# A change to a kernel

A Trainium2 kernel in Tile. Each change is traced through the code before it is run; then its result is given, and at the end why.

## The inputs

From the reference program:

~~~python
D_MODEL = 2048
BATCH = 1
SEQ = 512
DEPTH = 1
CHUNK = 64
D_MIX = D_MODEL
D_CONV = D_MIX // 2
CONV_GROUPS = 16
D_RWKV = D_MIX - D_CONV
RWKV_HEAD = 64
N_RWKV_HEADS = D_RWKV // RWKV_HEAD
CONV_WIDTH = 31
D_DECAY_LORA = 64
D_AAA_LORA = 64
D_GATE_LORA = 160
N_GROUPS = 4
EXPERTS_PER_GROUP = 8
N_EXPERTS = N_GROUPS * EXPERTS_PER_GROUP
TOP_K = 2
D_EXPERT = 512
MOE_BLOCK = 128
RMS_EPS = 1e-6
LN_EPS = 1e-5
GN_EPS = 64e-5
D_IN = 2 * D_CONV + 3 * D_RWKV + D_DECAY_LORA + D_AAA_LORA + D_GATE_LORA
D_SHIFT = D_IN - 2 * D_CONV
HEAD_DIM = 64
N_Q_HEADS = D_MODEL // 128
N_KV_HEADS = 4
Q_PER_KV = N_Q_HEADS // N_KV_HEADS
ATTN_W = N_Q_HEADS * HEAD_DIM
KV_W = N_KV_HEADS * HEAD_DIM
WINDOW = 128
BLOCK = 128
SSM_W = D_MODEL // 2
GROUP = 16
N_GROUPS_2 = SSM_W // GROUP
STATE = 64
IN_SIZES = (ATTN_W, KV_W, KV_W, ATTN_W, SSM_W, SSM_W, D_MODEL, D_MODEL)
IN_W = sum(IN_SIZES)
NORM_EPS = 1e-6
_drawn_inputs = setup_inputs
def setup_inputs(seed=0):
    out = dict(first_inputs(seed))
    for name, value in second_inputs(seed + 1).items():
        if name != "x":
            out[name + "_2"] = value
    return out
def setup_inputs(seed=0):
    import zlib
    import numpy as np
    out = dict(_drawn_inputs(seed))
    spreads = {}
    factors = {'conv_ln_b': 3.121,
     'w_lora_up': 4.907,
     'k_k': 3.623,
     'gn_g': 3.386,
     'gn_b': 3.27,
     'router_group_b': 6.141,
     'router_expert_b': 5.189,
     'norm_final': 2.785,
     'norm_w_2': 8.0,
     'q_norm_w_2': 8.0,
     'k_norm_w_2': 8.0,
     'sinks_2': 30.418,
     'A_re_2': 64.0,
     'A_im_2': 64.0,
     'log_dt_2': 64.0,
     'B_re_2': 64.0,
     'B_im_2': 64.0,
     'C_re_2': 64.0,
     'C_im_2': 64.0,
     'b_glu_2': 53.397}
    for name, (base, spread) in spreads.items():
        noise = np.random.default_rng([zlib.crc32(name.encode()), seed]).standard_normal(out[name].shape)
        drawn = base * np.exp(spread * noise) if base else spread * noise
        out[name] = __import__('jax').numpy.asarray(drawn.astype(out[name].dtype))
    for name, factor in factors.items():
        out[name] = (out[name] * factor).astype(out[name].dtype)
    return out
~~~

## The kernel

This version passes the check below. Parts that the changes do not touch are left out, as marked.

~~~python
import math
from contextlib import ExitStack
import numpy as np
import concourse.bass as bass
import concourse.tile as tile
from concourse import mybir
F32 = mybir.dt.float32
F32R = mybir.dt.float32r
BF16 = mybir.dt.bfloat16
I32 = mybir.dt.int32
# ... lines 11 to 17 stand in the diff
T = 512
D = 2048
KT = 16
LC = 4
NCH = T // LC
CONV = ((), (), (0,), (), (2,), (), (4,), ())
FILL = (1, 3, 5, 6, 7)
POOL = (0, 1, 2, 4, 3)
# ... lines 26 to 34 left out
VEC2 = {"q_norm": 0, "k_norm": 1, "b_glu": 2, "D": 18, "g1": 26, "g2": 42, "gg": 58}
# ... lines 36 to 39 left out
def split(nc, x, h, l, eng=None):
    nc.scalar.activation(h, x, AF.Copy)
# ... lines 42 to 47 left out
    def tile(self, *args, **kw):
        self.n += 1
        return self.pools[(self.n - 1) // 2 % len(self.pools)].tile(*args, **kw)
def setup(k):
    nc, tc, ctx = k.nc, k.tc, k.ctx
    c = k.const = ctx.enter_context(tc.tile_pool(name="const", bufs=1))
    k.ident = c.tile([128, 128], F32, name="ident")
    nc.vector.memset(k.ident, 1.0)
    nc.gpsimd.affine_select(k.ident, k.ident, pattern=[[1, 128]], compare_op=OP.is_equal, fill=0.0, base=0,
                            channel_multiplier=-1)
# ... lines 58 to 77 left out
def weights(k, src, kts, m, key="w", eng=None):
    nc = k.nc
    raw = k.wraw.tile([128, kts, m], F32, name=key + "raw")
    k.wload = nc.sync.dma_start(raw, src)
# ... lines 82 to 85 left out
def mm3(nc, ps, ah, al, bh, bl, first, last):
    nc.tensor.matmul(ps, ah, bh, start=first, stop=False)
    nc.tensor.matmul(ps, ah, bl, start=False, stop=False)
    nc.tensor.matmul(ps, al, bh, start=False, stop=last)
def dense(k, src, act, kts, m, chunk=4, key="w", eng=None, fill=None):
# ... lines 91 to 93 left out
    for k0 in range(0, kts, chunk):
        n = min(chunk, kts - k0)
        wh, wl = weights(k, src[:, k0:k0 + n], n, m, key, eng)
# ... lines 97 to 109 left out
def rsqrt(k, pool, x, shape, out=None):
# ... lines 111 to 114 left out
    nc.scalar.activation(t, y, AF.Square)
# ... lines 116 to 120 left out
def token_rstd(k, pool, ssq, n, eps, name):
    nc = k.nc
    m = ssq.shape[1]
    r = pool.tile([128, m], F32, name=name)
    nc.vector.tensor_scalar(r, ssq, 1.0 / n, eps, op0=OP.mult, op1=OP.add)
    nc.gpsimd.tensor_tensor(r, r, k.mhalf[:, 0:m], op=OP.pow)
    return r
def phase_a(k):
# ... lines 129 to 138 left out
    for h in range(2):
        s = slice(h * 64, (h + 1) * 64)
        for i, op in enumerate((OP.is_gt, OP.is_ge)):
            nc.gpsimd.affine_select(upper[s, i], upper[s, i], pattern=[[1, 64]], compare_op=op, fill=0.0, base=0,
                                    channel_multiplier=-1)
# ... lines 144 to 159 left out
    k.psd = keep.enter_context(tc.tile_pool(name="psd", bufs=4, space=PSUM))
    psr = keep.enter_context(tc.tile_pool(name="psr", bufs=4, space=PSUM))
    tmp = keep.enter_context(tc.tile_pool(name="tmp", bufs=2, side=LEFT))
    uctx = ExitStack()
    up = uctx.enter_context(tc.tile_pool(name="u", bufs=1, side=LEFT))
    uh = up.tile([128, KT, T], F32R, name="uh")
    ul = up.tile([128, KT, T], F32R, name="ul")
    pl = [k.psd.tile([128, T], F32, name="pd") for _ in range(2)]
    with ExitStack() as s:
        xp = s.enter_context(tc.tile_pool(name="xin", bufs=4, side=RIGHT))
        acc = xp.tile([128, T], F32, name="acc", bufs=1)
        for i in range(KT):
            xt = xp.tile([128, T], F32, name="xt")
            nc.sync.dma_start(xt, a["xT"][:, i])
            g = vec(k, "norm_mix", i)
            nc.scalar.activation(uh[:, i], xt, AF.Copy, scale=g)
# ... lines 176 to 178 left out
            for ps, (wh, wl) in zip(pl, ws):
                mm3(nc, ps, wh[:, i % 4], wl[:, i % 4], uh[:, i], ul[:, i], i == 0, i == KT - 1)
            if i:
                sq = xp.tile([128, T], F32, name="xsq")
                nc.scalar.activation(sq, xt, AF.Square)
                nc.gpsimd.tensor_add(acc, acc, sq)
            else:
                nc.scalar.activation(acc, xt, AF.Square)
        pr = psr.tile([128, T], F32, name="pr")
        nc.tensor.matmul(pr, k.ones, acc, start=True, stop=True)
        nc.vector.tensor_scalar(acc, pr, 1.0 / D, 1e-6, op0=OP.mult, op1=OP.add)
        rsqrt(k, xp, acc, [128, T], R)
    un = (uh, ul)
    def shifted(ps, mi, x):
        sc = tmp.tile([128, T], F32, name="sg")
        nc.vector.tensor_mul(sc, ps, R)
        nc.scalar.activation(x, sc, AF.Copy, scale=omu[:, mi:mi + 1])
        o = VEC["mu_r"][0] + mi
        nc.vector.scalar_tensor_tensor(x[:, 1:], sc[:, 0:T - 1], k.vec[:, o:o + 1], x[:, 1:], op0=OP.mult,
                                       op1=OP.add)
        return x
    dH = tc.dram_tile([4, 128, 3 * 512], F32, name="dH")
    def w_out(half, held=None):
        mh, ml = mix[half]
        for i, n in enumerate((3, 0, 1, 2) if half else range(4)):
            ns = slice(n * 512, (n + 1) * 512)
# ... lines 205 to 211 stand in the diff
                    ts = slice(t * 128, (t + 1) * 128)
                    mm3(nc, ps[t], mh[:, j, ts], ml[:, j, ts], wh[:, 0], wl[:, 0], j == 0 and ps is not held,
# ... lines 214 to 230 stand in the diff
        sgm = tmp.tile([128, T], F32, name="sg")
        nc.vector.tensor_mul(sgm, pg, R)
        nc.scalar.activation(sgm, sgm, AF.Sigmoid)
        nc.gpsimd.tensor_mul(sgm, sgm, R)
        pv = dense(k, a["w_conv"][p, 0], un, KT, 128)
        ug = cp.tile([128, T + 30], F32, name="ug", bufs=bufs)
        nc.gpsimd.memset(ug[:, 0:30], 0.0)
        nc.vector.tensor_mul(ug[:, 30:], pv, sgm)
        return ug
    def conv_taps(p, ug):
# ... lines 241 to 248 left out
        for j in range(1, 31):
            w = k.vec[:, o + j:o + j + 1]
            if pool:
                pr = cp1.tile([128, T], F32, name="tap")
                nc.scalar.activation(pr, ug[:, j:j + T], AF.Copy, scale=w)
                nc.gpsimd.tensor_add(cv[p], cv[p], pr)
            else:
                nc.vector.scalar_tensor_tensor(cv[p], ug[:, j:j + T], w, cv[p], op0=OP.mult, op1=OP.add)
    def inverse(g):
        with tc.tile_pool(name="inv", bufs=1, side=RIGHT) as ip_:
# ... lines 259 to 268 left out
            def diagonal(src):
                w = LW[0:64]
                nc.scalar.activation(w, src.rearrange("m a b -> m b a"), AF.Copy)
                dT = tc.dram_tile([64, 32, 32], F32, name="dT")
                nc.scalar.dma_start(dT, w)
                for i in range(4):
                    q = slice(i * 16, (i + 1) * 16)
                    nc.scalar.dma_start(dg4[i * 32:(i + 1) * 32, :, i], dT[q].rearrange("g b a -> b g a"))
            def times(x):
                ps = psr.tile([128, 16, 32], F32, name="pr")
# ... lines 279 to 284 left out
            for s in range(31):
                n, m = s + 1, 31 - s
                t = it[:, 0:n * m].rearrange("p (a b) -> p a b", a=n)
                nc.vector.tensor_mul(t, X[:, 0:n, s:s + 1].to_broadcast([128, n, m]),
                                     L[:, s:s + 1, s + 1:].to_broadcast([128, n, m]))
# ... lines 290 to 297 left out
            nc.scalar.activation(ry, ps, AF.Copy)
            ps = times(ry)
            nc.scalar.activation(rx, ps, AF.Copy)
# ... lines 301 to 304 left out
    co = cctx.enter_context(tc.tile_pool(name="convo1", bufs=1, side=RIGHT))
    cp = cp1 = cctx.enter_context(tc.tile_pool(name="conv1", bufs=2, side=RIGHT))
    cv = {}
    rctx = ExitStack()
    rp = rctx.enter_context(tc.tile_pool(name="rw", bufs=2, side=RIGHT))
    r1 = rctx.enter_context(tc.tile_pool(name="r1", bufs=1, side=RIGHT))
    r2 = rctx.enter_context(tc.tile_pool(name="r2", bufs=2, side=RIGHT))
# ... lines 312 to 317 left out
    shifted(pl[0], 24, lo)
    nc.scalar.activation(lo[0:64], lo[0:64], AF.Tanh)
    sq = tmp.tile([128, T], F32, name="sq")
    shifted(pl[1], 25, sq)
    nc.scalar.activation(gd0, sq, AF.Sigmoid)
    sq = tmp.tile([128, T], F32, name="sq")
    shifted(dense(k, a["w_l2"], un, KT, 128), 26, sq)
    nc.scalar.activation(gd1, sq[0:32], AF.Sigmoid)
    dG = tc.dram_tile([8, 128, T], F32, name="dG")
    dY = tc.dram_tile([128, 8, T], F32, name="dYr")
    for p in range(8):
        cs = slice(p * 128, (p + 1) * 128)
# ... lines 330 to 336 left out
        pw = psr.tile([128, T], F32, name="pr")
        nc.tensor.matmul(pw, wa[:, 0], lo, start=True, stop=True)
        sg = r1.tile([128, T], F32, name="sg")
        nc.scalar.activation(sg, pw, AF.Sigmoid, bias=vec(k, "w0", p))
        pa = psr.tile([128, T], F32, name="pr")
# ... lines 342 to 344 left out
        nc.vector.tensor_tensor_scan(sg, resets.rearrange("p c t -> p (c t)"), sg, 0.0, op0=OP.mult, op1=OP.add)
        pt = r1.tile([128, 8, 65], F32, name="pt")
        nc.vector.memset(pt[:, :, 0:1], 1.0)
        nc.scalar.activation(pt[:, :, 1:65], c3(sg), AF.Exp, scale=-EXPC)
        ip = r1.tile([128, T], F32, name="ip")
        nc.scalar.activation(ip, sg, AF.Exp, scale=EXPC)
        nc.scalar.activation(pc[:, p], pt[:, :, 64], AF.Copy)
        kkr = r1.tile([128, T], F32, name="kkr")
        nc.scalar.activation(kkr, kx, AF.Copy, scale=vec(k, "k_k", p))
        sq = r1.tile([128, T], F32, name="sq")
        nc.scalar.activation(sq, kkr, AF.Square)
        pn = psr.tile([128, T], F32, name="pr")
        head_sums(k, pn, sq, r1, "hs")
        nc.vector.tensor_scalar(sq, pn, 1e-24, None, op0=OP.max)
# ... lines 359 to 368 left out
        pb = psr.tile([128, T], F32, name="pr")
# ... lines 370 to 375 left out
        pg = psr.tile([128, T], F32, name="pr")
# ... lines 377 to 379 left out
        nc.scalar.activation(gt, pg, AF.Copy, scale=vec(k, "gn_g", p))
# ... lines 381 to 387 left out
                ps = psr.tile([128, 4, 2, 64], F32, name="pr")
# ... lines 389 to 403 left out
            ps = psr.tile([128, 4, 128], F32, name="pr")
# ... lines 405 to 407 left out
            ps = psr.tile([128, 4, 128], F32, name="pr")
# ... lines 409 to 437 left out
    bp = sctx.enter_context(tc.tile_pool(name="bd", bufs=2, side=RIGHT))
    yp_ = sctx.enter_context(tc.tile_pool(name="yr", bufs=2, side=RIGHT))
# ... lines 440 to 442 left out
    def chunk(cc, g):
        bd = bp.tile([128, 4, 2, 5, 64], F32, name="bd", bufs=4)
        g4 = slice(4 * g, 4 * g + 4)
        lo_, hi = slice(0, 64), slice(64, 128)
# ... lines 447 to 450 left out
    def finish(y, t):
        ts = slice(t * 128, (t + 1) * 128)
        for q in range(2):
            g4 = slice(4 * q, 4 * q + 4)
            yp = y[:, g4]
            pm = psr.tile([128, 4, 128], F32, name="pr")
            nc.tensor.matmul(pm, k.blk, yp, start=True, stop=True)
            nc.vector.scalar_tensor_tensor(yp, pm, -1.0 / 64, yp, op0=OP.mult, op1=OP.add)
            sq = yp_.tile([128, 4, 128], F32, name="fsq", bufs=1)
            nc.scalar.activation(sq, yp, AF.Square)
            pv = psr.tile([128, 4, 128], F32, name="pr")
            nc.tensor.matmul(pv, k.blk, sq, start=True, stop=True)
            nc.vector.tensor_scalar(sq, pv, 1.0 / 64, 64e-5, op0=OP.mult, op1=OP.add)
            rs = rsqrt(k, tmp, sq, [128, 4, 128])
            nc.vector.tensor_mul(yp, yp, rs)
            gt = yp_.tile([128, 4, 128], F32, name="fgt", bufs=1)
            nc.scalar.dma_start(gt, dG[g4, :, ts].rearrange("a q t -> q a t"))
            bon = yp_.tile([128, 4, 128], F32, name="fbon", bufs=1)
            nc.scalar.dma_start(bon, dB[g4, :, ts].rearrange("a q t -> q a t"))
            nc.gpsimd.tensor_mul(yp, yp, gt)
            nc.gpsimd.tensor_add(yp, yp, bon)
            nc.sync.dma_start(dY[:, g4, ts], yp)
    cur = [chunk(0, g) for g in range(2)]
    for cc in range(8):
        if cc % 2 == 0:
            y = yp_.tile([128, 8, 128], F32, name="y")
        for g in range(2):
            g4 = slice(4 * g, 4 * g + 4)
            bd = cur[g]
            nxt = chunk(cc + 1, g) if cc < 7 else None
            kq = slice(0 if cc else 64, 128)
            pq = psr.tile([128, 2, 4, 64], F32, name="pr")
# ... lines 483 to 488 left out
            nc.scalar.activation(qs, pq[:, 0], AF.Copy)
            state = bd[0:64, :, :, 3]
            if nxt and cc:
                nc.vector.tensor_mul(nxt[0:64, :, :, 3], state,
                                     pc2[:, g4, :, cc:cc + 1].to_broadcast([64, 4, 2, 64]))
            if cc:
# ... lines 495 to 498 left out
                nc.scalar.activation(ys, pq[:, 1], AF.Copy)
            for h in range(2):
                hr = slice(h * 64, (h + 1) * 64)
                pu = psr.tile([64, 4, 64], F32, name="pr")
                for i in range(4):
                    nc.tensor.matmul(pu[:, i], XB[hr, (4 * g + i) * 8 + cc], qs[hr, i], start=True, stop=True)
                nc.scalar.activation(state[:, :, h], pu, AF.Copy)
            if nxt:
                ptt = psr.tile([64, 4, 2, 64], F32, name="pr")
# ... lines 508 to 514 left out
            py = psr.tile([128, 4, 64], F32, name="pr")
# ... lines 516 to 521 left out
            else:
                nc.scalar.activation(ys, py, AF.Copy)
# ... lines 524 to 526 left out
    for i, p in enumerate(FILL):
# ... lines 528 to 537 left out
    with tc.tile_pool(name="ln", bufs=1, side=LEFT) as lp:
# ... lines 539 to 542 left out
        nc.scalar.activation(mean, pm, AF.Copy, scale=1.0 / 1024)
        pv = k.psd.tile([128, T], F32, name="pd")
        for p in range(8):
            nc.vector.tensor_sub(cv[p], cv[p], mean)
            sq = lp.tile([128, T], F32, name="lsq", bufs=2)
            nc.scalar.activation(sq, cv[p], AF.Square)
            nc.tensor.matmul(pv, k.ones, sq, start=p == 0, stop=p == 7)
# ... lines 550 to 556 left out
    sctx.close()
    cpx.close()
    held = w_out(0)
    xctx.close()
    cctx.close()
    k.hctx = ExitStack()
    k.hp = k.hctx.enter_context(tc.tile_pool(name="hp", bufs=1, side=RIGHT))
    k.hT = k.hp.tile([128, KT, T], F32, name="hT")
# ... lines 565 to 575 stand in the diff
        nc.scalar.dma_start(yp, dY[:, p])
        split(nc, yp, mix[1][0][:, p], mix[1][1][:, p])
    w_out(1, held)
    mctx.close()
    keep.close()
def routing_setup(k):
# ... lines 582 to 588 stand in the diff
    k.ssq = c.tile([128, 4, 4], F32, name="ssq")
# ... lines 590 to 601 stand in the diff
                  + [("down", j) for j in range(4)] for e in (p, p + 1)])
    ready = []
    k.loads = 0
    def slot(left=False):
        i = k.loads % sum(NW)
        k.loads += 1
        return W[int(left or i >= NW[0])].tile([128, 4 * 512], F32, name="w")
    def ahead(n=1, most=sum(NW)):
        for _ in range(min(n, most - len(ready))):
            n = next(order)
            ready.append(load(slot(n[1] == "down" and n[0] >= 30), *n))
    def take(*x):
        if not ready:
# ... lines 615 to 637 stand in the diff
    c = k.bc
    hT, lg = k.hT, k.lg
    dX = k.dX = tc.dram_tile([KT, 128, T], F32, name="dX1")
    iota = c.tile([128, 64], F32, name="iota")
    nc.gpsimd.iota(iota, pattern=[[1, 64]], base=1, channel_multiplier=0, allow_small_or_imprecise_dtypes=True)
    ramp = c.tile([128, 8], F32, name="ramp")
    nc.gpsimd.iota(ramp, pattern=[[-1, 8]], base=8, channel_multiplier=0, allow_small_or_imprecise_dtypes=True)
    one16 = c.tile([128, 128], BF16, name="one16")
    nc.gpsimd.memset(one16, 1.0)
    tri16 = c.tile([128, 128], BF16, name="tri16")
    nc.gpsimd.affine_select(tri16, one16, pattern=[[1, 128]], compare_op=OP.is_gt, fill=0.0, base=0,
# ... lines 649 to 661 stand in the diff
    ps0 = ctx.enter_context(tc.tile_pool(name="b_ps0", bufs=1, space=PSUM))
    ps1 = ctx.enter_context(tc.tile_pool(name="b_ps1", bufs=2, space=PSUM))
    ps2 = ctx.enter_context(tc.tile_pool(name="b_ps2", bufs=4, space=PSUM))
    def slots(rank, cols):
        n = rank.shape[2]
        oh = bf.tile([128, 4, n, 64], F32, name="oh")
        nc.vector.tensor_tensor(oh, iota[:, None, None, :].to_broadcast([128, 4, n, 64]),
                                rank[:, :, :, None].to_broadcast([128, 4, n, 64]), op=OP.is_equal)
        pi = ps2.tile([128, cols.shape[2]], F32, name="pb")
        for t in range(4):
            nc.tensor.matmul(pi[0:64 * n], oh[:, t].rearrange("q a s -> q (a s)"), cols[:, t], start=t == 0, stop=t == 3)
# ... lines 673 to 682 stand in the diff
            q = slice(i * 64, (i + 1) * 64)
            nc.vector.tensor_copy(info[q], pi[q, 3 * i:3 * i + 2])
        return info
# ... lines 686 to 702 stand in the diff
        oht = bp.tile([128, 4, 128], F32R, name="oht")
        nc.scalar.activation(oht[0:m], po[0:m], AF.Copy)
        return xT, info, oht
    with ExitStack() as s:
        rt = s.enter_context(tc.tile_pool(name="rt", bufs=1, side=LEFT))
        def tile_(sh, name):
            return rt.tile([128] + sh, F32, name=name)
        ssq = tile_([4], "ssqt")
        nc.vector.reduce_sum(ssq, k.ssq, axis=AX.X)
        r = token_rstd(k, rt, ssq, D, 1e-6, "rstd1")
        nc.vector.tensor_mul(lg, lg, r[:, :, None].to_broadcast([128, 4, 36]))
        nc.vector.tensor_add(lg, lg, k.rb[:, None, :].to_broadcast([128, 4, 36]))
        def first_max(x, n, rampn, nm):
            m = tile_([4], nm + "m")
            nc.vector.reduce_max(m, x, axis=AX.X)
            e = tile_([4, n], nm + "e")
            nc.vector.tensor_tensor(e, x, m[:, :, None].to_broadcast([128, 4, n]), op=OP.is_equal)
            nc.vector.tensor_mul(e, e, rampn[:, None, :].to_broadcast([128, 4, n]))
            m_ = tile_([4], nm + "n")
            nc.vector.reduce_max(m_, e, axis=AX.X)
            nc.vector.tensor_tensor(e, e, m_[:, :, None].to_broadcast([128, 4, n]), op=OP.is_equal)
            return m, e
        gl = lg[:, :, 0:4]
        el = lg[:, :, 4:36].rearrange("q t (g e) -> q t g e", g=4)
        gm, sel = first_max(gl, 4, ramp[:, 0:4], "g")
        pr = tile_([4, 4, 8], "pr")
        nc.vector.tensor_mul(pr, el, sel[:, :, :, None].to_broadcast([128, 4, 4, 8]))
        eg = tile_([4, 8], "eg")
        nc.vector.reduce_sum(eg, pr.rearrange("q t g e -> q t e g"), axis=AX.X)
# ... lines 732 to 737 left out
        nc.vector.tensor_add(both, oh1, oh2)
        sb = sel[:, :, :, None].to_broadcast([128, 4, 4, 8])
        nc.vector.tensor_mul(M, sb, both[:, :, None, :].to_broadcast([128, 4, 4, 8]))
        m3 = M.rearrange("q t g e -> q t (g e)")
        pk = ps2.tile([128, 4, 32], F32, name="pb")
        for t in range(4):
            for i in range(t):
# ... lines 745 to 754 stand in the diff
            nc.scalar.activation(ex, ex, AF.Exp)
            pg = tile_([4], "pg")
            nc.vector.reduce_sum(pg, ex, axis=AX.X)
            nc.vector.reciprocal(pg, pg)
            g1, g2, x2 = tile_([4], "g1"), tile_([4], "g2"), tile_([4], "x2")
            nc.vector.tensor_sub(x2, m2, m1)
            nc.scalar.activation(x2, x2, AF.Exp)
# ... lines 762 to 765 left out
            nc.vector.tensor_mul(oh1, oh1, g1[:, :, None].to_broadcast([128, 4, 8]))
            nc.vector.tensor_mul(oh2, oh2, g2[:, :, None].to_broadcast([128, 4, 8]))
            nc.vector.tensor_add(oh1, oh1, oh2)
            nc.vector.tensor_mul(G2[:, :, :, 0].rearrange("q t (g e) -> q t g e", g=4), sb,
                                 oh1[:, :, None, :].to_broadcast([128, 4, 4, 8]))
            nc.vector.tensor_copy(G2[:, :, :, 1], r[:, :, None].to_broadcast([128, 4, 32]))
            pk = ps2.tile([128, 32], F32, name="pb")
            for t in range(4):
                nc.tensor.matmul(pk, one16, m3[:, t], start=t == 0, stop=t == 3)
            nc.vector.tensor_copy(cnt, pk)
# ... lines 776 to 789 stand in the diff
        for j0 in range(0, KT, 4):
            for wi, which in enumerate(("gate", "up")):
                ws = [load(e, which, j0 // 4) for e in es]
                for j in range(4):
                    for i, w in enumerate(ws):
                        q = slice(i * 64, (i + 1) * 64)
                        nc.tensor.matmul(pgu[wi][q], xT[:, j0 + j, q], w[:, j * 512:(j + 1) * 512],
                                         start=j0 + j == 0, stop=j0 + j == KT - 1)
        if then is not None:
            then()
# ... lines 800 to 808 stand in the diff
        hidT = bp.tile([128, 4, 128], F32, name="hidT", bufs=1)
        nc.scalar.activation(hidT[:, :, nq], ph[:, :, nq], AF.Copy)
        post = last() if last is not None else None
        for n in range(4):
            py = ps1.tile([128, 512], F32, name="py")
            ws = [load(e, "down", n) for e in es]
            for j in range(4):
                for i, w in enumerate(ws):
                    q = slice(i * 64, (i + 1) * 64)
                    nc.tensor.matmul(py[q], hidT[:, j, q], w[:, j * 512:(j + 1) * 512], start=j == 0, stop=j == 3)
            yh = bp.tile([128, 512], F32R, name="yh")
            yl = bp.tile([128, 512], F32R, name="yl")
            nc.scalar.activation(yh[nq], py[nq], AF.Copy, scale=info[nq, 0:1])
            nc.vector.scalar_tensor_tensor(yl[nq], py[nq], info[nq, 0:1], yh[nq], op0=OP.mult, op1=OP.subtract)
            for f in range(4 * n, 4 * n + 4):
                ps = ps2.tile([128, T], F32, name="pb")
                fs = slice((f % 4) * 128, (f % 4) * 128 + 128)
                og = oht[nq].rearrange("q t s -> q (t s)")
                nc.tensor.matmul(ps, yh[nq, fs], og, start=True, stop=False)
                nc.tensor.matmul(ps, yl[nq, fs], og, start=False, stop=True)
                nc.vector.tensor_add(hT[:, f], hT[:, f], ps)
                if post is not None:
                    post(f)
    def prep(p):
        fr[p] = turned(*ready.pop(p))
    def overflow():
# ... lines 835 to 838 left out
        with tc.If(most > 64):
            rank = c.tile([128, 4, 32], F32, name="rank")
            nc.vector.tensor_copy(rank, rankM)
            with tc.For_i(0, T // 64 - 1):
# ... lines 843 to 846 left out
                with tc.For_i(0, 32) as e:
                    left = nc.values_load(ci[0:1, bass.ds(e, 1)], min_val=0, max_val=T)
                    with tc.If(left > 0):
                        re = bp.tile([128, 4, 1], F32, name="re")
                        nc.vector.tensor_copy(re, rank[:, :, bass.ds(e, 1)])
                        ge = bp.tile([128, 4, 1, 3], F32, name="ge")
                        nc.vector.tensor_copy(ge, G2[:, :, bass.ds(e, 1)])
                        main(*turned(*first(re, ge)), (e,), load1)
    def last():
        k.bctx.close()
        k.uctx = ExitStack()
        up = k.uctx.enter_context(tc.tile_pool(name="u2", bufs=1, side=RIGHT))
        u = k.u = up.tile([128, KT, T], F32R, name="u2h"), up.tile([128, KT, T], F32R, name="u2l")
        def post(f):
            g = col(k, "g2", f)
            nc.scalar.activation(u[0][:, f], hT[:, f], AF.Copy, scale=g)
            nc.vector.scalar_tensor_tensor(u[1][:, f], hT[:, f], g, u[0][:, f], op0=OP.mult, op1=OP.subtract)
        return post
# ... lines 865 to 879 stand in the diff
def ssm_weights(k, psr):
    nc, tc, a = k.nc, k.tc, k.a
    k.dWin = tc.dram_tile([2, 128, 32, 128], F32, name="dWin")
    k.dCst = tc.dram_tile([2, 128, 32, 128], F32, name="dCst")
    k.dK = tc.dram_tile([32, 128, LC, 2, 16], F32, name="dK")
    NG = 8
    with ExitStack() as s:
# ... lines 887 to 892 left out
        for g in range(2):
            nc.scalar.dma_start(dt[g * 64:(g + 1) * 64], a["log_dt"][g:g + 1].to_broadcast([64, 32]))
# ... lines 895 to 898 left out
        V = nc.vector
        ts, tt, stt = V.tensor_scalar, V.tensor_tensor, V.scalar_tensor_tensor
        q, r, e = new("q"), new("r"), new("e")
        def nearest(o, x, f):
            ts(o, x, f, MAGIC, op0=OP.mult, op1=OP.add)
            ts(o, o, -MAGIC, None, op0=OP.add)
        def poly(o, x, cs):
            ts(o, x, cs[0], cs[1], op0=OP.mult, op1=OP.add)
            for c_ in cs[2:]:
                tt(o, o, x, op=OP.mult)
                ts(o, o, c_, None, op0=OP.add)
        inv = [1.0 / math.factorial(i) for i in range(9)]
        ts(dt, dt, -150.0, 150.0, op0=OP.max, op1=OP.min)
# ... lines 912 to 915 left out
        ts(q, q, 127.0, 0.0, op0=OP.add, op1=OP.max)
        ts(q, q, 255.0, None, op0=OP.min)
        qi = p1.tile([128, 32], I32, name="qi")
        V.tensor_copy(qi, q)
        ts(qi, qi, 23, None, op0=OP.logical_shift_left)
# ... lines 921 to 923 left out
        ts(r, x, -20.0, 20.0, op0=OP.max, op1=OP.min)
        ts(r, r, 1.0 / 64, None, op0=OP.mult)
        poly(e, r, inv[7:0:-1])
        tt(e, e, r, op=OP.mult)
        for _ in range(6):
            ts(r, e, 2.0, None, op0=OP.add)
# ... lines 930 to 932 left out
        nearest(q, th, 1.0 / (2 * math.pi))
        for cst in TWO_PI:
            stt(th, q, -cst, th, op0=OP.mult, op1=OP.add)
        ts(th, th, -PI_IN, PI_IN, op0=OP.max, op1=OP.min)
# ... lines 937 to 941 left out
        ts(mag, e, 1.0, None, op0=OP.add)
# ... lines 943 to 947 left out
        ts(pw[1][0], nr, 1.0, None, op0=OP.add)
# ... lines 949 to 970 left out
        for n in range(2, LC + 1):
            pw.append((new("p%dr" % n), new("p%di" % n)))
# ... lines 973 to 975 left out
        ts(k.a4[:, 1, 0], pw[LC][1], -1.0, None, op0=OP.mult)
        V.tensor_copy(k.a4[:, 1, 1], pw[LC][1])
        pk = psr.tile([128, 32, 16], F32, name="pr")
        for g0 in range(0, 32, NG):
            gs = slice(g0, g0 + NG)
            def b16(t):
                return tuple(y[:, gs, None].to_broadcast([128, NG, 16]) for y in t)
            def pair(name):
                return new(name + "r", (NG, 16)), new(name + "i", (NG, 16))
            B, C = pair("B"), pair("C")
            for i, n in enumerate(("re", "im")):
                nc.scalar.dma_start(B[i], a["B_" + n][:, gs])
                nc.scalar.dma_start(C[i], a["C_" + n][:, gs])
            aB = [pair("aB0")]
            cmul(aB[0], B, b16(cf), nc.gpsimd)
            nCi = new("nCi", (NG, 16))
            ts(nCi, C[1], -1.0, None, op0=OP.mult)
            for n in range(1, LC):
                aB.append(pair("aB%d" % n))
                cmul(aB[n], aB[0], b16(pw[n]), nc.gpsimd)
            cA = []
            for n in range(1, LC + 1):
                t = pair("cA%d" % n)
                cmul(t, C, b16(pw[n]), nc.gpsimd)
                ts(t[1], t[1], -1.0, None, op0=OP.mult)
                cA.append(t)
# ... lines 1002 to 1016 left out
                    ps = psr.tile([128, 4, 128], F32, name="pr")
# ... lines 1018 to 1034 left out
def phase_c(k, out):
# ... lines 1036 to 1047 left out
    k.psd = Turns([ctx.enter_context(tc.tile_pool(name="psd%d" % i, bufs=2, space=PSUM)) for i in (2, 3)])
    psr = ctx.enter_context(tc.tile_pool(name="psr2", bufs=3, space=PSUM))
    pss = ctx.enter_context(tc.tile_pool(name="pss2", bufs=1, space=PSUM))
    tmp = ctx.enter_context(tc.tile_pool(name="tmp2", bufs=2, side=LEFT))
    u = k.u
    with tc.tile_pool(name="nrm", bufs=2, side=LEFT) as np_:
        acc = [np_.tile([128, T], F32, name="acc%d" % i, bufs=1) for i in range(2)]
        for f in range(KT):
            sq = np_.tile([128, T], F32, name="nsq", bufs=4) if f else acc[0]
# ... lines 1057 to 1063 left out
        for x, r, e in ((acc[1], R, 1e-12), (acc[0], R1, 1e-6)):
            pr = psr.tile([128, T], F32, name="pr")
# ... lines 1066 to 1080 left out
    def qk_norm(x, n, sc):
        sq = tmp.tile([128, T], F32, name="sq")
        nc.scalar.activation(sq, x, AF.Square)
        pn = psr.tile([128, T], F32, name="pr")
        nc.tensor.matmul(pn, k.blk, sq, start=True, stop=True)
# ... lines 1086 to 1098 left out
    for i in range(2):
# ... lines 1100 to 1102 left out
        pt = psr.tile([128, 4, 128], F32, name="pr")
# ... lines 1104 to 1165 left out
        nc.gpsimd.affine_select(m, m, pattern=[[sgn, 128]], compare_op=op, fill=0.0, base=0, channel_multiplier=-sgn)
# ... lines 1167 to 1176 left out
                psc = psr.tile([128, 2, 2, 128], F32, name="pr")
# ... lines 1178 to 1196 left out
            pT = psr.tile([128, 2, 2, 128], F32, name="pr")
# ... lines 1198 to 1204 left out
            po = psr.tile([128, 2, 128], F32, name="pr")
# ... lines 1206 to 1214 left out
    def parked(n, m):
        d = tc.dram_tile([m, 128, T], F32, name="d" + n)
        for i in range(m):
            ps = dense(k, a[n][i], u, KT, 128)
            o = tmp.tile([128, T], F32, name="us")
# ... lines 1220 to 1228 left out
    def parked_load(d, i, name):
        x = tmp.tile([128, T], F32, name=name)
# ... lines 1231 to 1233 left out
    for i in range(8):
        yt = tmp.tile([128, LC, NCH], F32, name="yt")
        nc.scalar.dma_start(yt, dY[i * 128:(i + 1) * 128])
        ut = tmp.tile([128, LC, NCH], F32, name="kt")
        for g in range(4):
            nc.scalar.dma_start(ut[g * 32:(g + 1) * 32], dU[4 * i + g].rearrange("(j q) c -> q j c", j=LC))
        nc.vector.scalar_tensor_tensor(yt, ut, col(k, "D", i), yt, op0=OP.mult, op1=OP.add)
        gt = tmp.tile([128, T], F32, name="sq")
# ... lines 1242 to 1254 left out
    yp = ctx2.enter_context(tc.tile_pool(name="ysp", bufs=1, side=RIGHT))
    ys = (yp.tile([128, 8, T], F32R, name="ys_h"), yp.tile([128, 8, T], F32R, name="ys_l"))
    for i in range(8):
        sz = parked_load(dZ[i], i, "kt")
        nc.scalar.activation(sz, sz, AF.Silu)
        pb = dense(k, a["w_glu"][1, i], ge, 8, 128)
        sg = tmp.tile([128, T], F32, name="sq")
        nc.scalar.activation(sg, pb, AF.Sigmoid, bias=col(k, "b_glu", 8 + i))
        nc.vector.tensor_mul(sz, sz, sg)
        pa = dense(k, a["w_glu"][0, i], ge, 8, 128)
        yv = tmp.tile([128, T], F32, name="yt")
# ... lines 1266 to 1271 left out
    for i in range(KT):
        sa = parked_load(dGa[i], i, "sq")
# ... lines 1274 to 1278 left out
        pb = dense(k, a["w_ssm"][i], ys, 8, 128)
        nc.vector.tensor_mul(sb, sb, pb)
        nc.vector.tensor_add(sa, sa, sb)
        split(nc, sa, mh[:, i], ml[:, i])
    for f in range(KT):
        ps = dense(k, a["w_out2"][f], (mh, ml), KT, 128)
        xr = tmp.tile([128, T], F32, name="us")
        nc.scalar.dma_start(xr, k.dX[f])
        nc.vector.scalar_tensor_tensor(xr, xr, col(k, "g1", f), R1, op0=OP.mult, op1=OP.mult)
        nc.vector.tensor_add(xr, xr, ps)
        nc.sync.dma_start(out[f * 128:(f + 1) * 128], xr)
    ctx2.close()
    ctx.close()
def body(nc, tc, a, outs, upto="all"):
    with ExitStack() as ctx:
# ... lines 1294 to 1297 left out
        if upto == "a":
            ctx.callback(k.hctx.close)
            ctx.callback(k.bctx.close)
            for f in range(KT):
                nc.sync.dma_start(outs["out"][f * 128:(f + 1) * 128], k.hT[:, f])
            return
        phase_b(k, upto)
        if upto == "b":
            ctx.callback(k.hctx.close)
            for f in range(KT):
                nc.sync.dma_start(outs["out"][f * 128:(f + 1) * 128], k.hT[:, f])
            return
        phase_c(k, outs["out"])
def cols(w, kt):
    return np.ascontiguousarray(w.reshape(kt, 128, -1).transpose(1, 0, 2))
def layout(i):
    f = {n: np.asarray(v) for n, v in i.items()}
# ... lines 1315 to 1317 left out
    o["xT"] = np.ascontiguousarray(x.T.reshape(16, 128, T).transpose(1, 0, 2))
    sm = f["shift_mu"][0]
    lv = np.zeros((3, 128), np.float32)
    lv[0], lv[1], lv[2] = sm[3072:3200], sm[3200:3328], np.tile(sm[3328:3360], 4)
    v = {"mu_r": sm[:1024], "mu_k": sm[1024:2048], "mu_v": sm[2048:3072], "mu_l": lv, "r_k": f["r_k"][0]}
    parts = []
    for n, (_, w) in VEC.items():
        if n == "conv_dw":
            parts.append(f[n][0].reshape(31, 8, 128).transpose(2, 1, 0).reshape(128, 248))
        else:
            parts.append(np.asarray(v[n] if n in v else f[n][0]).reshape(w, 128).T)
    o["vec"] = np.ascontiguousarray(np.concatenate(parts, 1))
    w = f["w_in"][0]
    wt = cols(w, 16)
    def tl(c0, n, m=128):
        return np.ascontiguousarray(wt[:, :, c0:c0 + n * m].reshape(128, 16, n, m).transpose(2, 0, 1, 3))
    o["w_conv"] = np.ascontiguousarray(np.stack([tl(0, 8), tl(1024, 8)], 1))
    o["w_rkv"] = np.ascontiguousarray(np.stack([tl(2048, 8), tl(3072, 8), tl(4096, 8)], 1))
    o["w_l0"], o["w_l1"], o["w_l2"] = tl(5120, 1)[0], tl(5248, 1)[0], np.ascontiguousarray(np.tile(tl(5376, 1, 32)[0], 4))
    up = np.zeros((8, 128, 2, 128), np.float32)
    up[:, 0:64, 0] = f["w_lora_up"][0].reshape(64, 8, 128).transpose(1, 0, 2)
    up[:, 64:128, 1] = f["a_lora_up"][0].reshape(64, 8, 128).transpose(1, 0, 2)
    gl = f["g_lora_up"][0]
    o["lora_up"], o["g_lora"] = up, gl
    wo = f["w_out"][0].reshape(2, 8, 128, 4, 512)
    o["w_out"] = np.ascontiguousarray(wo.transpose(0, 3, 1, 2, 4))[:, :, :, :, None]
    rw = np.concatenate([f["router_group_w"][0], f["router_expert_w"][0]], 1)
    def rows(w):
# ... lines 1346 to 1355 stand in the diff
         g["D_skip"].reshape(8, 128).T, f["norm_final"].reshape(16, 128).T, g["norm_w"].reshape(16, 128).T], 1))
    o["sinks"] = g["sinks"][None]
    w2 = cols(g["w_in"], 16)
    c0 = 0
    for n, w in (("w_q", 8), ("w_k", 2), ("w_v", 2), ("w_ag", 8), ("w_u", 8), ("w_z", 8), ("w_ga", 16), ("w_gs", 16)):
        o[n] = np.ascontiguousarray(w2[:, :, c0:c0 + w * 128].reshape(128, 16, w, 128).transpose(2, 0, 1, 3))
        c0 += w * 128
    def tiles(w, kt):
        n = w.shape[1] // 128
        return np.ascontiguousarray(w.reshape(kt, 128, n, 128).transpose(2, 1, 0, 3))
    o["w_attn"], o["w_ssm"] = tiles(g["w_attn_proj"], 8), tiles(g["w_ssm_proj"], 8)
    gl = tiles(g["w_glu"], 8)
    o["w_glu"] = gl.reshape(2, 8, 128, 8, 128)
    o["w_out2"] = tiles(g["w_out"], 16)
    for n in ("A_re", "A_im"):
        o[n] = np.ascontiguousarray(g[n].reshape(32, 2, 64).transpose(1, 2, 0).reshape(128, 32))
    o["log_dt"] = np.ascontiguousarray(g["log_dt"].reshape(32, 2).T)
    for n in ("B_re", "B_im"):
        o[n] = np.ascontiguousarray(g[n].reshape(32, 2, 64, 16).transpose(1, 2, 0, 3).reshape(128, 32, 16))
    for n in ("C_re", "C_im"):
        o[n] = np.ascontiguousarray(g[n].reshape(32, 2, 16, 64).transpose(1, 3, 0, 2).reshape(128, 32, 16))
    return o
def kernel(**inputs):
    import concourse.bacc as bacc
    from concourse.bass_utils import run_bass_kernel_spmd
    arrays = {n + "_dram": np.ascontiguousarray(v) for n, v in layout(inputs).items()}
# ... lines 1382 to 1384 left out
    out = nc.dram_tensor("out_dram", (D, T), F32, kind="ExternalOutput").ap()
# ... lines 1386 to 1388 left out
    return np.ascontiguousarray(r.results[0]["out_dram"].T).reshape(1, T, D)
~~~

## The check

Each version is built for the chip and then run in the instruction-level simulator with its race detector on. The run must end, and the outputs must be finite and agree with the reference within bounds. A version can fail by a data race, a semaphore race, a deadlock, NaN or inf, wrong values, a read of memory that it has not written, or a refusal by the build. The simulator fills memory that was never written with NaN and refuses most reads of bytes that still belong to an earlier tile. Tile gives a tile its slot at its first write; tiles of one tag take their slots in the order in which the code first writes them, while other ready work may be reordered; a deadlock over slots is found when the kernel is built. The race detector takes semaphore waits and drains, with what follows from them, as order. Queue order serves between TensorE's matmuls and transposes, except in the row-tile case below; on another engine it does not order a compute instruction's write after an earlier compute instruction's read, whatever the distance. It also counts as data races, when nothing orders them, two engines on one PSUM bank and 32-partition quadrant, reads included; two matmuls from different row tiles of one tiling mode into one bank and quadrant; and two Pool instructions in which different Q7 cores both read or both write the same 16 partitions, the cores being counted from each operand's start partition. A wait on an engine's compute instruction covers its earlier compute instructions. Most reads of SBUF or PSUM bytes last written under another tensor's name are refused, padding included.

## Change 1, to the kernel above

~~~diff
--- before.py
+++ after.py
@@ -11,7 +11,7 @@
 AF = mybir.ActivationFunctionType
 OP = mybir.AluOpType
 AX = mybir.AxisListType
-NW = (7, 7)
+NW = (11, 5)
 BREAK = 7
 LEFT, RIGHT = "left", "right"
 PSUM = bass.MemoryType.PSUM
@@ -205,7 +205,7 @@
             ps = held if half and n == 3 else [k.psd.tile([128, T], F32, name="pd") for _ in range(4)]
             for j in range(8):
                 wh, wl = weights(k, a["w_out"][half, n, j], 1, 512, eng=None if half else nc.gpsimd)
-                if half and (j == 7 or i and j == 3):
+                if half and (j == 7 or i and j % 2):
                     with tc.issue_after(k.wload.ins):
                         k.ahead(1, NW[0])
                 for t in range(4):
@@ -214,17 +214,19 @@
                         j == 7 and (half == 1 or n < 3))
             if not half and n == 3:
                 return ps
+            xrs = []
             for t in range(4):
                 xr = (rm if half else cm).tile([128, 512], F32, name="xr", bufs=4)
                 ts = slice(t * 128, (t + 1) * 128)
                 nc.scalar.dma_start(xr, dH[t, :, ns] if half and n < 3 else a["x"][ts, ns])
                 nc.vector.tensor_add(xr, xr, ps[t])
                 if half:
-                    routed(k, psr, tmp, xr, n, t, i == 0)
-                    if i == 3:
-                        nc.gpsimd.dma_start(k.dH[ts], k.hq[:, t].rearrange("q j p -> q (j p)"))
+                    nc.gpsimd.dma_start(k.dH[ts, ns], xr)
+                    xrs.append(xr)
                 else:
                     nc.sync.dma_start(dH[t, :, ns], xr)
+            if half:
+                routed(k, psr, tmp, xrs, n, i)
     cctx, cpx = ExitStack(), ExitStack()
     def conv_gate(p, bufs):
         pg = dense(k, a["w_conv"][p, 1], un, KT, 128)
@@ -565,11 +567,11 @@
     routing_setup(k)
     mctx.close()
     rm = mctx.enter_context(tc.tile_pool(name="mixr", bufs=1, side=RIGHT))
-    k.hq = rm.tile([128, 4, KT, 128], F32, name="hq")
     k.dH = tc.dram_tile([T, D], F32, name="dTok")
     k.rw = rm.tile([128, KT, 36], F32, name="rw")
+    k.lgT = tmp.tile([128, T], F32, name="sg")
     nc.scalar.dma_start(k.rw, a["router_w"])
-    nc.vector.tensor_mul(k.rw, k.rw, k.gf[:, 1, :, None].to_broadcast([128, KT, 36]))
+    nc.vector.tensor_mul(k.rw, k.rw, k.gf[:, :, None].to_broadcast([128, KT, 36]))
     mix.append((rm.tile([128, 8, T], F32R, name="mixr_h"), rm.tile([128, 8, T], F32R, name="mixr_l")))
     for p in range(8):
         yp = tmp.tile([128, T], F32, name="sq")
@@ -582,7 +584,7 @@
     nc, tc, a = k.nc, k.tc, k.a
     k.bctx = ExitStack()
     c = k.bc = k.bctx.enter_context(tc.tile_pool(name="b_const", bufs=1, side=RIGHT))
-    k.gf = c.tile([128, 2, KT], F32, name="gf")
+    k.gf = c.tile([128, KT], F32, name="gf")
     nc.scalar.dma_start(k.gf, a["norm_ffn"])
     k.rb = c.tile([128, 36], F32, name="rb")
     nc.scalar.dma_start(k.rb, a["router_b"].to_broadcast([128, 36]))
@@ -590,12 +592,7 @@
     k.lg = c.tile([128, 4, 36], F32, name="lg")
     W = [k.bctx.enter_context(tc.tile_pool(name="expw", bufs=NW[0], side=RIGHT))]
     def load(w, e, which, j):
-        src = a["expert_w_" + which][bass.ds(e, 1)]
-        if which == "down":
-            nc.sync.dma_start(w.rearrange("p (j n) -> p j n", j=4),
-                              src.rearrange("o (p j) n -> (o p) j n", j=4)[:, :, j * 512:(j + 1) * 512])
-        else:
-            nc.sync.dma_start(w, src.rearrange("o (p j) f -> (o p) (j f)", j=KT)[:, j * 2048:(j + 1) * 2048])
+        nc.sync.dma_start(w, a["expert_w_" + which][bass.ds(e, 1), j].rearrange("o p f -> (o p) f"))
         return w
     order = iter([(e, which, j) for p in range(0, 32, 2)
                   for which, j in [(w, j) for j in range(KT // 4) for w in ("gate", "up")]
@@ -615,23 +612,40 @@
             ahead()
         return ready.pop(0)
     k.W, k.load, k.ahead, k.take, k.slot = W, load, ahead, take, slot
-def routed(k, psr, tmp, x, n, t, first):
+def routed(k, psr, tmp, xs, n, i):
     nc = k.nc
-    nc.vector.tensor_copy(k.hq[:, t, :, n * 32:(n + 1) * 32], x.rearrange("q (p j) -> q j p", j=KT))
-    pt = psr.tile([128, 4, 128], F32, name="pr")
-    for j in range(4):
-        nc.tensor.transpose(pt[:, j], x[:, j * 128:(j + 1) * 128], k.ident)
-    ht = k.hT[:, 4 * n:4 * n + 4, t * 128:(t + 1) * 128]
-    nc.scalar.activation(ht, pt, AF.Copy)
-    pl = psr.tile([128, 36], F32, name="pr")
-    for j in range(4):
-        nc.tensor.matmul(pl, ht[:, j], k.rw[:, 4 * n + j], start=j == 0, stop=j == 3)
-    if first:
-        nc.vector.tensor_copy(k.lg[:, t], pl)
+    for t, x in enumerate(xs):
+        pt = psr.tile([128, 4, 128], F32, name="pr")
+        for j in range(4):
+            nc.tensor.transpose(pt[:, j], x[:, j * 128:(j + 1) * 128], k.ident)
+        ht = k.hT[:, 4 * n:4 * n + 4, t * 128:(t + 1) * 128]
+        if i == 3 and t % 2:
+            nc.vector.tensor_copy(ht, pt)
+        else:
+            nc.scalar.activation(ht, pt, AF.Copy)
+    if i < 3:
+        pl = psr.tile([128, T], F32, name="pr")
+        for j in range(4):
+            nc.tensor.matmul(pl[0:36], k.rw[:, 4 * n + j], k.hT[:, 4 * n + j], start=j == 0, stop=j == 3)
+        if i == 0:
+            nc.scalar.activation(k.lgT[0:36], pl[0:36], AF.Copy)
+        else:
+            nc.vector.tensor_add(k.lgT[0:36], k.lgT[0:36], pl[0:36])
+        if i == 2:
+            pl = psr.tile([128, 4, 36], F32, name="pr")
+            for t in range(4):
+                nc.tensor.transpose(pl[:, t], k.lgT[0:36, t * 128:(t + 1) * 128], k.ident[0:36, 0:36])
+            nc.scalar.activation(k.lg, pl, AF.Copy)
     else:
-        nc.vector.tensor_add(k.lg[:, t], k.lg[:, t], pl)
-    sq = tmp.tile([128, 512], F32, name="sq")
-    nc.scalar.activation(sq, x, AF.Square, accum_out=k.ssq[:, t, n:n + 1])
+        pl = psr.tile([128, 4, 36], F32, name="pr")
+        for t in range(4):
+            for j in range(4):
+                nc.tensor.matmul(pl[:, t], k.hT[:, 4 * n + j, t * 128:(t + 1) * 128], k.rw[:, 4 * n + j],
+                                 start=j == 0, stop=j == 3)
+        nc.vector.tensor_add(k.lg, k.lg, pl)
+    for t, x in enumerate(xs):
+        sq = tmp.tile([128, 512], F32, name="sq")
+        nc.scalar.activation(sq, x, AF.Square, accum_out=k.ssq[:, t, n:n + 1])
 def phase_b(k, upto):
     nc, tc, a = k.nc, k.tc, k.a
     ctx = k.bctx2 = ExitStack()
@@ -649,13 +663,15 @@
                             channel_multiplier=-1)
     G2 = c.tile([128, 4, 32, 3], F32, name="G2")
     tok = c.tile([128, 4, 1], F32, name="tok")
-    nc.gpsimd.iota(tok, pattern=[[128, 4], [0, 1]], base=0, channel_multiplier=1,
+    nc.gpsimd.iota(tok, pattern=[[128, 4], [0, 1]], base=-T, channel_multiplier=1,
                    allow_small_or_imprecise_dtypes=True)
     nc.gpsimd.tensor_copy(G2[:, :, :, 2], tok.to_broadcast([128, 4, 32]))
     rankM = c.tile([128, 4, 32], F32, name="rankM")
     cnt = c.tile([128, 32], F32, name="cnt")
     cmax = c.tile([128, 1], I32, name="cmax")
-    xgp = k.bctx.enter_context(tc.tile_pool(name="xgp", bufs=2, side=RIGHT))
+    xgp = k.bctx.enter_context(tc.tile_pool(name="xgp", bufs=1, side=RIGHT))
+    xg = xgp.tile([128, D], F32, name="xg")
+    nc.gpsimd.memset(xg, 0.0)
     bf = ctx.enter_context(tc.tile_pool(name="b_front", bufs=2, side=LEFT))
     bp = ctx.enter_context(tc.tile_pool(name="b_work", bufs=2, side=LEFT))
     k.W.append(ctx.enter_context(tc.tile_pool(name="expw2", bufs=NW[1], side=LEFT)))
@@ -673,10 +689,9 @@
         return oh, pi
     def fetch(tokens, m):
         ix = bp.tile([128, 1], I32, name="ix", bufs=4)
-        nc.vector.tensor_copy(ix[0:m], tokens)
-        xg = xgp.tile([128, D], F32, name="xg")
-        nc.gpsimd.indirect_dma_start(xg[0:m], None, k.dH[:, :], bass.IndirectOffsetOnAxis(ap=ix[0:m, 0:1], axis=0))
-        return xg
+        nc.vector.tensor_scalar(ix[0:m], tokens, float(T), None, op0=OP.add)
+        nc.gpsimd.indirect_dma_start(xg[0:m], None, k.dH[:, :], bass.IndirectOffsetOnAxis(ap=ix[0:m, 0:1], axis=0),
+                                     bounds_check=T - 1, oob_is_err=False)
     def details(pi, n):
         info = bp.tile([128, 2], F32, name="info", bufs=4)
         for i in range(n):
@@ -686,17 +701,17 @@
     def first(rank, gates):
         n = rank.shape[2]
         oh, pi = slots(rank, gates.rearrange("q t e three -> q t (e three)"))
-        xg = fetch(pi[0:64 * n, 2:3], 64 * n)
-        return oh, details(pi, n), xg
-    def turned(oh, info, xg):
+        fetch(pi[0:64 * n, 2:3], 64 * n)
+        return oh, details(pi, n)
+    def turned(oh, info):
         m = 64 * oh.shape[2]
-        xT = bf.tile([128, KT, 128], F32, name="xT")
+        xT = bf.tile([128, KT, 128], F32, name="xT", bufs=1)
         for j0 in range(0, KT, 4):
             ps = ps2.tile([128, 4, 128], F32, name="pb")
             for j in range(4):
                 nc.tensor.transpose(ps[:, j, 0:m], xg[0:m, (j0 + j) * 128:(j0 + j + 1) * 128], k.ident[0:m, 0:m])
             nc.vector.tensor_mul(xT[:, j0:j0 + 4, 0:m], ps[:, :, 0:m],
-                                 k.gf[:, 0, j0:j0 + 4, None].to_broadcast([128, 4, m]))
+                                 k.gf[:, j0:j0 + 4, None].to_broadcast([128, 4, m]))
         po = ps2.tile([128, 4, 128], F32, name="pb")
         for t in range(4):
             nc.tensor.transpose(po[0:m, t], oh[:, t].rearrange("q a s -> q (a s)"), k.ident)
@@ -745,10 +760,8 @@
                 nc.tensor.matmul(pk[:, t], one16, m3[:, i], start=i == 0, stop=False)
             nc.tensor.matmul(pk[:, t], tri16, m3[:, t], start=t == 0, stop=True)
         ranked = nc.vector.scalar_tensor_tensor(rankM, pk, 1.0, m3, op0=OP.add, op1=OP.mult)
-        early = []
-        for p in range(2):
-            oh, pi = slots(rankM[:, :, 2 * p:2 * p + 2], tok)
-            early.append((oh, fetch(pi[:, 0:1], 128)))
+        oh, pi = slots(rankM[:, :, 0:2], tok)
+        fetch(pi[:, 0:1], 128)
         with tc.issue_after(ranked.ins):
             ex = tile_([4, 4], "ex")
             nc.vector.tensor_sub(ex, gl, gm[:, :, None].to_broadcast([128, 4, 4]))
@@ -776,14 +789,11 @@
             cm = tile_([1], "cm")
             nc.vector.reduce_max(cm, cnt, axis=AX.X)
             nc.vector.tensor_copy(cmax, cm)
-        for p, (oh, xg) in enumerate(early):
-            pi = ps2.tile([128, 6], F32, name="pb")
-            for t in range(4):
-                nc.tensor.matmul(pi, oh[:, t].rearrange("q a s -> q (a s)"),
-                                 G2[:, t, 2 * p:2 * p + 2].rearrange("q e three -> q (e three)"), start=t == 0,
-                                 stop=t == 3)
-            early[p] = oh, details(pi, 2), xg
-    ready = dict(enumerate(early))
+        pi = ps2.tile([128, 6], F32, name="pb")
+        for t in range(4):
+            nc.tensor.matmul(pi, oh[:, t].rearrange("q a s -> q (a s)"),
+                             G2[:, t, 0:2].rearrange("q e three -> q (e three)"), start=t == 0, stop=t == 3)
+        ready = {0: (oh, details(pi, 2))}
     def main(xT, info, oht, es, load=k.take, then=None, last=None):
         nq = slice(0, 64 * len(es))
         pgu = [ps0.tile([128, 512], F32, name=n) for n in ("pgate", "pup")]
@@ -800,9 +810,8 @@
         sl = bf.tile([128, 512], F32, name="sl", bufs=1)
         nc.scalar.activation(sl[nq], pgu[0][nq], AF.Silu, scale=info[nq, 1:2])
         hid = bf.tile([128, 4, 128], F32, name="hid", bufs=1)
-        nc.vector.scalar_tensor_tensor(hid[nq].rearrange("q j p -> q p j"),
-                                       pgu[1][nq].rearrange("q (p j) -> q p j", j=4), info[nq, 1:2],
-                                       sl[nq].rearrange("q (p j) -> q p j", j=4), op0=OP.mult, op1=OP.mult)
+        nc.vector.scalar_tensor_tensor(hid[nq].rearrange("q j p -> q (j p)"), pgu[1][nq], info[nq, 1:2], sl[nq],
+                                       op0=OP.mult, op1=OP.mult)
         ph = ps2.tile([128, 4, 128], F32, name="pb")
         for j in range(4):
             nc.tensor.transpose(ph[:, j, nq], hid[nq, j], k.ident[nq, nq])
@@ -865,15 +874,20 @@
     k.ahead(NW[1])
     fr = {}
     prep(0)
+    def ahead_of(p):
+        pair = slice(2 * p, 2 * p + 2)
+        ready[p] = first(rankM[:, :, pair], G2[:, :, pair])
     for p in range(16):
-        if 0 < p < 15:
-            pair = slice(2 * p + 2, 2 * p + 4)
-            ready[p + 1] = first(rankM[:, :, pair], G2[:, :, pair])
-        main(*fr.pop(p), (2 * p, 2 * p + 1), k.take, (lambda: prep(p + 1)) if p < 15 else None,
+        soon = p < 15 and p != BREAK
+        if soon:
+            ahead_of(p + 1)
+        main(*fr.pop(p), (2 * p, 2 * p + 1), k.take, (lambda: prep(p + 1)) if soon else None,
              last if p == 15 and upto != "b" else None)
         if p == BREAK:
             k.ahead(sum(NW), sum(NW) - 1)
             overflow()
+            ahead_of(p + 1)
+            prep(p + 1)
     ctx.close()
     if upto == "b":
         k.bctx.close()
@@ -1346,10 +1360,13 @@
         return w.reshape(16, 128, -1).transpose(1, 0, 2)
     o["router_w"] = np.ascontiguousarray(rows(rw))
     nf = f["norm_ffn"][0]
-    o["norm_ffn"] = np.ascontiguousarray(np.stack([nf.reshape(128, 16), rows(nf)[:, :, 0]], 1))
+    o["norm_ffn"] = np.ascontiguousarray(rows(nf)[:, :, 0])
     o["router_b"] = np.concatenate([f["router_group_b"], f["router_expert_b"]], 1)
-    for n in ("gate", "up", "down"):
-        o["expert_w_" + n] = f["expert_w_" + n][0]
+    for n in ("gate", "up"):
+        o["expert_w_" + n] = np.ascontiguousarray(
+            f["expert_w_" + n][0].reshape(32, 4, 4, 128, 512).transpose(0, 1, 3, 2, 4)).reshape(32, 4, 128, 2048)
+    o["expert_w_down"] = np.ascontiguousarray(
+        f["expert_w_down"][0].reshape(32, 4, 128, 4, 512).transpose(0, 3, 2, 1, 4)).reshape(32, 4, 128, 2048)
     g = {n[:-2]: f[n] for n in f if n.endswith("_2")}
     o["vec2"] = np.ascontiguousarray(np.concatenate(
         [np.tile(g["q_norm_w"], 2)[:, None], np.tile(g["k_norm_w"], 2)[:, None], g["b_glu"].reshape(16, 128).T,
~~~

### Trace

1. Hunks in order.
 - `NW` goes from (7,7) to (11,5).
 - `k.ahead(1, NW[0])` is called on more trips of `w_out`.
 - The `xr` tiles are collected in `xrs`, each stored to `k.dH[ts, ns]`; `routed` runs once per `n`.
 - `hq` goes; `lgT` (tag `sg` in `tmp`) comes; `gf` becomes `[128, KT]`.
 - `load` reads pre-tiled weights as one `[128, 2048]` block.
 - `routed` is rewritten: transposes, logits held transposed, a separate last trip.
 - `tok` gets base -512; `xg` becomes one zeroed tile.
 - `fetch` adds 512 and skips out-of-range rows.
 - `xT` drops to one slot; the `early` pair shrinks to pair 0.
 - `hid` is in plain order; the pair loop changes around `BREAK`.
 - `layout` re-tiles the expert weights and `norm_ffn`.

2. Space. A `w` tile is 4·512·4 = 8192 bytes. In phase A `expw` grows 4·8192 = 32768 bytes, and `hq` (4·16·128·4 = 32768) leaves. In phase B the right side gains 32768 and loses one `xg` (8192). The left loses 2·8192 of `expw2` and one `xT` (16·128·4 = 8192). That is +24576 against -24576, and `gf` saves 64 bytes. `lgT` takes an existing `sg` slot. While `routing_setup` runs the old `mctx` contents are still open; those lines are left out, so that moment cannot be totalled. The later sums do not grow.

3. Does the prefetch put a tile into the wrong pool? In half 1, trip i = 0 calls `ahead` at j = 7 only; i = 1, 2, 3 call it at j = 1, 3, 5, 7. That makes 13 calls, capped by `most - len(ready)` at 11. Loads 0 to 10 satisfy `i < 11`, so all use `W[0]`; `W[1]` does not exist yet and is not indexed. In phase B `k.ahead(NW[1])` issues loads 11 to 15 into `W[1]`, five tiles in five slots.

4. Slots around `BREAK`. A pair takes 16 gate/up and 8 down tiles, 24 in all. After p = 7, 192 loads are done and `ready` is empty. 192 % 16 = 0, and `k.ahead(16, 15)` fills slot numbers 0 to 14: eleven in `W[0]`, four in `W[1]`. One left slot stays free. Under (7,7), 192 % 14 = 10, and 13 loads left seven and six held, so the one free slot was also on the left. `load1` is in left-out lines; the free slot is on the same side as before. Afterwards the sixteenth take shares a pair with tile 14. Whichever pool it lands in, tiles 0 to 13 have had their matmuls traced, so at least one slot of either pool can be released. Later takes come in pairs, below five slots. No cycle shows.

5. `w_out(1)`: four `xr` with `bufs=4` live through `routed`, whose last readers are the `Square` activations and the store. The next trip's `xr` needs only those and the transposes, all earlier in the code. `psr` has four banks: four `pt`, each freed by one copy, then `pl`. No tile waits on a later one.

6. Router values. Trips run n = 3, 0, 1, 2. For i < 3, `pl[0:36]` is `rw.T @ hT`: stationary `[128, 36]`, moving `[128, 512]`, one 2 KiB bank. At i = 0 an activation writes `lgT[0:36]`; i = 1, 2 add to it, with one PSUM input. Rows 36 to 127 of `lgT` and `pl` are never read. At i = 2, four transposes `[36,128] -> [128,36]` use `ident[0:36, 0:36]`; then `k.lg` is written whole. At i = 3 four groups share one bank. The Trainium skill's PSUM page says a first matmul clears the bits of the whole bank and not its data. Group t finishes j = 3 before group t+1 starts, so no open sum is lost. `k.lg` then receives n = 2. All sixteen `hT` blocks are summed once.

7. Can `lgT` lose its slot to another `sg`? The printed `sg` users in `tmp` (`shifted`, the gate of `conv_gate`) come earlier, and its first write is at i = 0. `keep.close()` comes after its last read at i = 2.

8. Feature order. The token row now holds feature f at column f, so `xT[:, kt]` holds feature kt·128 + p. Gate: reshape (32,4,4,128,512) with transpose (0,1,3,2,4) gives [e, a, p, b, f], feature a·512 + b·128 + p. The matmul uses block a = `j0 // 4` and columns `j * 512`, which match. `gf[p, kt]` from `rows(nf)` matches both `xT` and `rw`. Down: (32,4,128,4,512) transposed (0,3,2,1,4) gives [e, n, p, j, c], hidden j·128 + p. `hid` in order `(j p)` transposes to `hidT[p, j]`, the same hidden unit.

9. `load`: `[bass.ds(e, 1), j]` leaves `[1, 128, 2048]`, merged as `(o p)`. The outer step is 4·128·2048 elements while 128 rows span 262144, so the merge is not a contiguous one; the old source's was. The outer size is 1, so the merge is well defined mathematically. How the builder treats it is not printed; this stays a small doubt. Destination and source are both `[128, 2048]`.

10. Empty expert slots. `tok` runs from -512 to -1 (t = 0, q = 0 gives -512; t = 3, q = 127 gives -1). A filled slot's one-hot sum returns it exactly in fp32; an empty slot returns 0. After `+ 512.0` filled rows give 0 to 511 and empty ones 512, above `bounds_check=T - 1`, so they are skipped with `oob_is_err=False`. What do those rows hold? Initially zero from `nc.gpsimd.memset(xg, 0.0)`, which covers all 128 partitions and D columns; later an older token row, finite. `info` of an empty slot is zero in both columns, so `Silu(0)` and the `info[nq, 1:2]` product give 0. Neither NaN nor unwritten bytes enter.

11. One `xg`, one `xT`. `prep(0)` transposes `xg` before `ahead_of(1)` fetches into it; Tile sees the same tile and waits. In `main(p)` the gate/up matmuls read `xT(p)`; only then `then()` runs `prep(p + 1)`, which writes the next `xT`. At p = 7 `soon` is false, so the overflow's own `turned` and `fetch` find `xT` unclaimed and no pending row in `xg`; afterwards `ahead_of(8)` and `prep(8)` refill them. At p = 15 nothing is prepared. `ready[1]` now comes from `ahead_of(1)` at p = 0, so no pair is missing.

12. DRAM order for `dTok`: sixteen GpSimd stores write `[128, 512]` blocks covering all 512 by 2048 elements. The gather reads `k.dH[:, :]`, a Tile DRAM tile, so it waits on every store. The skill's DMA page says queue placement does not order two DMAs and the completion semaphore does; Tile places that wait.

13. Forecast. No printed line yields a race, cycle or wrong index. The riskiest new access is the shared `xg`, whose skipped rows are read; the full memset and the zero `info` close it. Remaining doubt is the size-1 merge in `load` and the unprinted space and `load1` lines. A pass is expected.

Verdict before the run: it passes the check (chance of passing: 82 in 100).

### Result

The version passed the check. It also gave the right result on a Trainium2 chip.

## Why change 1 passed

A near version deadlocked:

~~~text
DeadlockException: Deadlock detected!
Tile w_11161 (needed by I-11162, InstDMACopy from kernel.py::595) is waiting for a slot of tag 'w' (without tag= or offset=, a tile's tag is its name) of pool 'expw' (bufs=11); all of that tag's slots are held by w_10790, w_10792, w_10794, w_10796, w_10798, w_10800, w_10802, w_10804, w_10806, w_10808, w_10810.
Tile xT_10899 (needed by I-10835, BassTileConditionalBlock from kernel.py::848) is waiting for a slot of tag 'xT' (without tag= or offset=, a tile's tag is its name) of pool 'b_front' (bufs=1); all of that tag's slots are held by xT_10615.
[cut]
~~~

From that version to this one:

~~~diff
--- before.py
+++ after.py
@@ -875,13 +875,18 @@
     fr = {}
     prep(0)
+    def ahead_of(p):
+        pair = slice(2 * p, 2 * p + 2)
+        ready[p] = first(rankM[:, :, pair], G2[:, :, pair])
     for p in range(16):
-        if p < 15:
-            pair = slice(2 * p + 2, 2 * p + 4)
-            ready[p + 1] = first(rankM[:, :, pair], G2[:, :, pair])
-        main(*fr.pop(p), (2 * p, 2 * p + 1), k.take, (lambda: prep(p + 1)) if p < 15 else None,
+        soon = p < 15 and p != BREAK
+        if soon:
+            ahead_of(p + 1)
+        main(*fr.pop(p), (2 * p, 2 * p + 1), k.take, (lambda: prep(p + 1)) if soon else None,
              last if p == 15 and upto != "b" else None)
         if p == BREAK:
             k.ahead(sum(NW), sum(NW) - 1)
             overflow()
+            ahead_of(p + 1)
+            prep(p + 1)
     ctx.close()
     if upto == "b":
~~~

The easiest place to break is the one-slot `xT` (`bufs=1`) across `overflow()`. The overflow branch calls `main(*turned(*first(re, ge)), (e,), load1)`, so its conditional block needs an `xT` of its own.

This version sets `soon = p < 15 and p != BREAK`. At p = 7 `main` therefore gets no `prep(p + 1)`. Pair 7's gate and up matmuls are the last readers of the current `xT`, and they stand before the block. The slot can thus be freed, and `ahead_of(p + 1)` and `prep(p + 1)` run only after `overflow()`.

The near version prepared pair 8 inside `main` at p = 7. Its message says `xT_10899`, needed by a `BassTileConditionalBlock`, waits for the only slot, held by `xT_10615`, which is likely pair 8's tile. That tile's readers are in `main` for p = 8, after the block in the code. The message also shows all eleven `expw` slots held, likely by the loads `k.ahead(sum(NW), sum(NW) - 1)` put there for pair 8. The message does not say whose load `w_11161` is.

The rule comes from code and message: a tile kept over a block that needs the same one-slot tag, and whose reads cannot be reordered ahead of that block, cannot give up its slot.

The trace in hindsight. The forecast was right. Step 11 decided it: "At p = 7 `soon` is false" and the overflow's calls "find `xT` unclaimed". It did not spell out the deadlock that this avoids, but it named the protecting condition. 

Step 2 (the moment inside `routing_setup`) and step 4 (`load1`) rested on left-out lines. The pass settles that the build finds space and no slot cycle. It also settles the doubt of step 9: the `(o p)` merge over the size-1 dimension builds, and the right result on a chip is reported. Neither the message nor the result shows whether the overflow branch was taken at run time.

To carry over. When a tag is cut to one slot, look for code between a tile's write and its last read that needs a tile of the same tag, above all a conditional block; here pair 8's `prep` had to move after `overflow()`.
